# A change to a kernel

A Trainium2 kernel in raw Bass. Each change is traced through the code before it is run; then its result is given, and at the end why.

## The inputs

From the reference program:

~~~python
D_MODEL = 1024
BATCH = 1
SEQ = 256
DEPTH = 1
DEC_BATCH = 8
DEC_SEQ = 1
PAST_LEN = 256
PAGE_SIZE = 128
DA_HEADS = 4
DA_HD = 64
DA_WIDTH = DA_HEADS * 2 * DA_HD
SA_HEADS = 8
SA_HD = 64
SA_WIDTH = SA_HEADS * SA_HD
IDX_HEADS = 8
IDX_HD = 64
TOPK_MAX = 256
PEER_HEADS = 8
PEER_NKEYS = 128
PEER_N = PEER_NKEYS * PEER_NKEYS
PEER_QD = 256
PEER_TOPK = 16
PEER_BLOCK = 128
Q_BLOCK = 128
LN_EPS = 1e-5
RMS_EPS = 1e-5
ALPHA = (2.0 * DEPTH) ** 0.25
BETA = (8.0 * DEPTH) ** -0.25
_SPLITS = (DA_WIDTH, DA_WIDTH, DA_WIDTH, SA_WIDTH, SA_WIDTH, SA_WIDTH,
           IDX_HEADS * IDX_HD, IDX_HD, IDX_HEADS, D_MODEL, D_MODEL)
N_IN = sum(_SPLITS)
kernel_name = 'hybrid_diffattn_dsa_peer_step'
~~~

The reference program's inputs, by name, type and shape:

~~~text
x_prompt: float32 [1, 256, 1024]
x_sample: float32 [8, 1, 1024]
cache_da_k: float32 [1, 20, 128, 4, 2, 64]
cache_da_v: float32 [1, 20, 128, 4, 128]
cache_sa_k: float32 [1, 20, 128, 8, 64]
cache_sa_v: float32 [1, 20, 128, 8, 64]
cache_idx_k: float32 [1, 20, 128, 64]
page_table: int32 [8, 2]
w_in: float32 [1, 1024, 5704]
lambda_q1: float32 [1, 64]
lambda_k1: float32 [1, 64]
lambda_q2: float32 [1, 64]
lambda_k2: float32 [1, 64]
da_subln_g: float32 [1, 128]
w_a_up: float32 [1, 512, 1024]
w_b_up: float32 [1, 512, 1024]
w_out: float32 [1, 1024, 1024]
ln1_g: float32 [1, 1024]
ln1_b: float32 [1, 1024]
peer_wq: float32 [1, 1024, 2048]
peer_sub_keys: float32 [1, 8, 2, 128, 128]
peer_u: float32 [1, 16384, 1024]
peer_v: float32 [1, 16384, 1024]
ln2_g: float32 [1, 1024]
ln2_b: float32 [1, 1024]
~~~

## The kernel

This version passes the check below. Parts that the changes do not touch are left out, as marked.

~~~python
import math
from contextlib import ExitStack
import numpy as np
import concourse.bass as bass
import concourse.mybir as mybir
F32 = mybir.dt.float32
U32 = mybir.dt.uint32
I32 = mybir.dt.int32
ALU = mybir.AluOpType
ACT = mybir.ActivationFunctionType
AX = mybir.AxisListType
P = 128
D = 1024
DC = D // P
TP, TS = 256, 8
T = TP + TS
PAST = 256
PAGE = 128
PAGES = PAST // PAGE
KEYS = PAST + 1
HD = 64
SUBHEADS = 8
NSEL = 64
SCALE = HD ** -0.5
ALPHA = 2.0 ** 0.25
LAM_INIT = 0.8 - 0.6 * math.exp(0.0)
EPS = 1e-5
NEG = -1e30
TAKEN = -3e38
HC = 16
NK = 128
TOP = 16
TOKEN_TILES = [(0, P), (P, P), (TP, TS)]
QA, QS, QI, KA, KS, VA, VS, KI, WI, GA, GB = 0, 4, 8, 12, 16, 20, 24, 28, 29, 30, 38
Z_TILES, GATE_TILES = 30, 16
EARLY_GATES = 12
UP_AT = Z_TILES + GATE_TILES
OUT_AT = UP_AT + DC
WQ_AT = OUT_AT + DC
TILES = WQ_AT + HC
RING = 4
KV_TILES = KI + 1 - KA
C_IDENT, C_ONES, C_IOTA, C_IOTA16 = 0, P, 2 * P, 3 * P
C_EXPAND = C_IOTA16 + TOP
C_HEADROW = C_EXPAND + 64
C_DIAG = C_HEADROW + 64
C_PAIR = C_DIAG + TS
C_HEAD = C_PAIR + 4
CONSTS = C_HEAD + 8
B_SPARSE, B_CAUSAL = 4, 12
BIASES = 13
SMALL = 1736
SB_FIRST, SB_SECOND, SBIAS = 2 * KEYS, 2 * KEYS + 1, 2 * KEYS + 2
P_LN1G, P_LN1B, P_LN2G, P_LN2B, P_SUBLN, P_LAM, PARAMS = 0, 8, 16, 24, 32, 33, 37
SCORE_UNITS = [(0, 0, 0, 4), (0, 1, 0, 4), (1, 0, 0, 2), (1, 0, 2, 2), (1, 1, 0, 2), (1, 1, 2, 2)]
PT_TILES = [(0, 0), (1, 0), (1, 1)]
UNIT_ORDER = (["wi"] + [f"idx{u}" for u in range(6)] + ["v_diff0", "v_diff1", "v_sparse0", "v_sparse1"]
# ... lines 58 to 61 left out
UNIT = {name: n for n, name in enumerate(UNIT_ORDER)}
ROT, ROT_AT = 3, 5
RMS = 4 * T
def build_program(nc, x_t, weights, experts_u, experts_v, k_diff, k_sparse, k_idx, v_diff, v_sparse,
                  page_table, sub_keys, params, consts, alibi, sample_bias, kv_out, y_out):
    with ExitStack() as ctx:
        def region(name, words, dt=F32, parts=P):
            return ctx.enter_context(nc.sbuf_tensor(name, [parts, words], dt))
        names = """x_loaded consts_loaded params_loaded alibi_loaded table_loaded subkeys_loaded
            tiles_done z_even_free z_odd_free kv_stored y_stored
            unit_filled qpad_zero qpad_ready wi_ready lam_products lam_ready pool_chain dve_chain act_chain
# ... lines 73 to 75 left out
            samp_max samp_exp samp_attn pad_zero pad_filled out_sample_ready
            rms_square rms_recip rms_root up_b_filled up_b_free up_a_free merged out_free
            ln_stat ln_centred ln_square ln_recip ln_root ln_scaled ln_even ln_odd
            q_evac score_filled score_free u_done gelu_done route_ready route_exp gates_normed
            route_filled route_copied tok_ready rows_ready g_filled g_free g_applied
            v_filled acc_added acc_ready""".split()
        S = {n: ctx.enter_context(nc.semaphore(n)) for n in names}
        w_loaded = [ctx.enter_context(nc.semaphore(f"w_loaded{s}")) for s in range(RING)]
        v_loaded = [ctx.enter_context(nc.semaphore(f"v_loaded{s}")) for s in range(2)]
        k_loaded = [ctx.enter_context(nc.semaphore(f"k_loaded{s}")) for s in range(2)]
        vc_loaded = [ctx.enter_context(nc.semaphore(f"vc_loaded{s}")) for s in range(TS)]
        drained = [ctx.enter_context(nc.semaphore(f"drained{s}")) for s in range(ROT)]
        ring = region("ring", RING * D)
        xt = region("xt", DC * T)
        ht = region("ht", DC * T)
# ... lines 91 to 93 left out
        sbias = region("sbias", SBIAS)
        arena = region("arena", P * T)
        work = region("work", 8192)
        small = region("small", SMALL)
        class Carve:
            def __init__(self, of):
                self.of, self.at = of, 0
            def __call__(self, words):
                self.at += words
                return self.of[:, self.at - words:self.at]
# ... lines 104 to 125 left out
        gelu_all = arena[:, :].rearrange("p (b t) -> p b t", t=T)
# ... lines 127 to 134 left out
        pre = work[:, 0:DC * T].rearrange("p (c t) -> p c t", c=DC)
        squares = work[:, 8 * 384:8 * 384 + DC * T].rearrange("p (c t) -> p c t", c=DC)
        y_t = pre
        subk = work[:, 6144:8192].rearrange("p (n k) -> p n k", n=HC)
        route_val = work[:, 0:768].rearrange("p (g n k) -> p g n k", g=3, n=HC)
        route_idx = work[:, 768:1536].bitcast(U32).rearrange("p (g n k) -> p g n k", g=3, n=HC)
        route_idxf = work[:, 1536:2304].rearrange("p (g n k) -> p g n k", g=3, n=HC)
        cand = work[:, 3072:5120]
        onehot = work[:, 5120:7168]
        rest = [work[:, 7168 + 256 * n:7424 + 256 * n] for n in range(2)]
        p1 = work[:, 0:1024].rearrange("p (s k) -> p s k", s=8)
        p2 = work[:, 1024:2048].rearrange("p (s k) -> p s k", s=8)
        gtmp = work[:, 7168:8192].rearrange("p (q n) -> p q n", q=2)
        vring = [ring[:, :].rearrange("p (s n) -> p s n", s=4),
                 work[:, 3072:7168].rearrange("p (s n) -> p s n", s=4)]
        c = Carve(small)
        mx = c(32)
        sums = c(32)
# ... lines 153 to 159 left out
        phase = c.at
# ... lines 161 to 167 left out
        c.at = phase
        ln_mean, ln_root = c(T), c(T)
        c.at = phase
        up_tmp = [c(T), c(T)]
        c.at = phase
        q_sb = [c(T), c(T)]
        rest128 = [c(P) for _ in range(3)]
        c.at = phase
        top_val = c(3 * P).rearrange("p (g n) -> p g n", g=3)
        top_pos = c(P).bitcast(U32)
        pos_part = c(P).bitcast(U32)
        pos_f = c(P)
        first_id = c(3 * P).rearrange("p (g n) -> p g n", g=3)
        second_id = c(3 * P).rearrange("p (g n) -> p g n", g=3)
        denom = c(24).rearrange("p (g n) -> p g n", g=3)
        assert c.at <= SMALL, c.at
        slots = work[:, 2048:2048 + 3 * T].rearrange("p (n t) -> p n t", n=3)
        tok = work[:, 2048 + 3 * T:2048 + 3 * T + 24].rearrange("p (n t) -> p n t", n=3)
        h = ht[:, :].rearrange("p (c t) -> p c t", c=DC)
        acc = xt[:, :].rearrange("p (c t) -> p c t", c=DC)
        ident = cst[:, C_IDENT:C_IDENT + P]
        ones = cst[:, C_ONES:C_ONES + P]
        iota = cst[:, C_IOTA:C_IOTA + P]
        iota16 = cst[:, C_IOTA16:C_IOTA16 + TOP]
        psum = ctx.enter_context(nc.psum_tensor("psum", [P, 8, 512], F32))
        def bank(name):
            return psum[:, ROT_AT + UNIT[name] % ROT, :]
        def s_view(buf, qt):
            return (buf[:, 0:1024] if qt == 0 else buf[:, 1024:3072]).rearrange("p (m k) -> p m k", m=8)
        def of_unit(heads, unit):
            _, i, j0, n = unit
            return heads.rearrange("p (j i) k -> p i j k", i=2)[:, i, j0:j0 + n, :]
        def await_unit(eng, name):
            eng.wait_ge(S["unit_filled"], UNIT[name] + 1)
        def drain_unit(ins, name):
            ins.then_inc(drained[UNIT[name] % ROT], 1)
        def await_drained(eng, name):
            eng.wait_ge(drained[UNIT[name] % ROT], UNIT[name] // ROT + 1)
        class Chain:
            def __init__(self, eng, sem):
                self.eng, self.sem, self.n = eng, sem, 0
            def put(self, ins):
                self.n += 1
                ins.then_inc(self.sem, 1)
            def settle(self):
                self.eng.wait_ge(self.sem, self.n)
            def __call__(self, ins):
                self.put(ins)
                self.settle()
        uses = [len(range(s, TILES, RING)) for s in range(RING)]
        U_SLOT = TILES % RING
        block = ctx.enter_context(nc.Block())
        @block.sync
        def _(sp):
            sp.dma_start(xt[:, :], x_t).then_inc(S["x_loaded"], 16)
            for t in range(RING):
                sp.dma_start(ring[:, t * D:(t + 1) * D], weights[t]).then_inc(w_loaded[t], 16)
            def load_tile(i, s, t):
                sp.wait_ge(S["tiles_done"], t - RING + 1)
                sp.dma_start(ring[:, s * D:(s + 1) * D], weights[t]).then_inc(w_loaded[s], 16)
            with sp.Fori(1, TILES // RING) as i:
                for s in range(RING):
                    load_tile(i, s, i * RING + s)
            for t in range(TILES // RING * RING, TILES):
                load_tile(0, t % RING, t)
            for b in range(RING):
                s = (U_SLOT + b) % RING
                sp.wait_ge(S["tiles_done"], TILES - RING + b + 1)
                sp.dma_start(ring[:, s * D:(s + 1) * D], experts_u[b]).then_inc(w_loaded[s], 16)
            with sp.Fori(1, NK // RING) as i:
                for k in range(RING):
                    s = (U_SLOT + k) % RING
                    sp.wait_ge(S["u_done"], i * RING + k - RING + 1)
                    sp.dma_start(ring[:, s * D:(s + 1) * D], experts_u[i * RING + k]).then_inc(w_loaded[s], 16)
            sp.wait_ge(S["u_done"], NK)
            sp.dma_start(vring[0], experts_v[0:4].rearrange("b p n -> p b n")).then_inc(v_loaded[0], 16)
            sp.wait_ge(S["gates_normed"], 1)
            sp.dma_start(vring[1], experts_v[4:8].rearrange("b p n -> p b n")).then_inc(v_loaded[1], 16)
            with sp.Fori(1, NK // 8) as i:
                for q in range(2):
                    sp.wait_ge(S["v_filled"], (i * 2 + q - 1) * DC)
                    sp.dma_start(vring[q], experts_v[bass.ds(i * 8 + q * 4, 4)].rearrange("b p n -> p b n"))\
                        .then_inc(v_loaded[q], 16)
            for k in range(0, DC, 2):
                sp.wait_ge(S["ln_even"], DC // 2 + k // 2 + 1)
                sp.wait_ge(S["ln_odd"], DC // 2 + k // 2 + 1)
                sp.dma_start(y_out[:, k:k + 2, :], y_t[:, k:k + 2, :]).then_inc(S["y_stored"], 16)
            sp.wait_ge(S["y_stored"], 16 * DC // 2)
            sp.wait_ge(S["kv_stored"], 16)
        @block.gpsimd
        def _(pool):
# ... lines 259 to 262 left out
            def page_of(b, g):
                return pool.value_load(table[0:1, b * PAGES + g:b * PAGES + g + 1], min_val=0,
                                       max_val=k_idx.shape[0] - 1)
            def load_keys(b):
                buf, sem = kbuf[b % 2], k_loaded[b % 2]
                for g in range(PAGES):
                    page = page_of(b, g)
                    cols = slice(g * PAGE, (g + 1) * PAGE)
                    pool.dma_start(buf["diff"][:, :, cols], k_diff[bass.ds(page, 1)].rearrange("o p j k -> p (o j) k"))\
                        .then_inc(sem, 16)
                    pool.dma_start(buf["sparse"][:, :, cols], k_sparse[bass.ds(page, 1)].rearrange("o p j k -> p (o j) k"))\
                        .then_inc(sem, 16)
                    pool.dma_start(buf["idx"][:, cols], k_idx[bass.ds(page, 1)].rearrange("o p k -> p (o k)"))\
                        .then_inc(sem, 16)
            def load_values(b):
                for g in range(PAGES):
                    page = page_of(b, g)
                    for kind, cache in (("diff", v_diff), ("sparse", v_sparse)):
                        pool.dma_start(vbuf[b][kind][:, g, :], cache[bass.ds(page, 1)].rearrange("o p e -> p (o e)"))\
                            .then_inc(vc_loaded[b], 16)
# ... lines 283 to 318 left out
            with pool.Fori(0, 2) as i:
                for k in range(4):
                    n = i * 4 + k
                    pool.wait_ge(S["up_a_free"], 4 + n + 1)
                    pool.wait_ge(S["table_loaded"], 16)
                    m = merged[:, bass.ds(n, 1), :].rearrange("p o t -> p (o t)")
                    pool.tensor_tensor(m, m, up_tmp[k % 2], ALU.add).then_inc(S["merged"], 1)
            pool.wait_ge(S["gelu_done"], 4 + NK)
            pool.sem_inc(S["g_applied"], 2)
            with pool.Fori(0, T // 8) as i:
                for q in range(2):
                    pool.wait_ge(S["g_free"], 2 + i * 2 + q + 1)
                    pool.wait_ge(S["table_loaded"], 16)
                    cells = gelu_all[:, :, bass.ds(i * 8 + q * 4, 4)].rearrange("p b t -> p t b")
                    pool.tensor_tensor(cells, gtmp[:, q, :].rearrange("p (t b) -> p t b", t=4), cells, ALU.mult)\
                        .then_inc(S["g_applied"], 1)
        @block.scalar
        def _(act):
# ... lines 337 to 342 left out
            def evac_z(n, tile):
                act.wait_ge(S["tiles_done"], tile + 1)
                act.wait_ge(S["consts_loaded"], 16)
                act.activation(z[:, bass.ds(tile, 1), :].rearrange("p o t -> p (o t)"), psum[:, 0, 0:T], ACT.Copy)\
                    .then_inc(S["z_even_free"], 1)
# ... lines 348 to 361 left out
            def prompt_exp(kind, buf, col):
                for u, (qt, i, j0, n) in enumerate(SCORE_UNITS):
                    act.wait_ge(S[f"{kind}_max"], u + 1)
                    for m in range(2 * j0 + i, 2 * (j0 + n) + i, 2):
                        at = col + qt * 8 + m
                        row = s_view(buf, qt)[:, m, :]
                        act.activation(row, row, ACT.Exp, bias=mx[:, at:at + 1], accum_out=sums[:, at:at + 1])\
                            .then_inc(S[f"{kind}_exp"], 1)
            def sample_exp(n, kind):
                act.wait_ge(S["samp_max"], n + 1)
                act.activation(s_samp[kind][0:64, :], s_samp[kind][0:64, :], ACT.Exp,
                               bias=samp_small[0:64, n:n + 1], accum_out=samp_small[0:64, 2 + n:3 + n])\
                    .then_inc(S["samp_exp"], 1)
            def evac_gate(n):
                act.wait_ge(S["tiles_done"], Z_TILES + n + 1)
                act.activation(gate[:, n, :], psum[:, n % 2, 0:T], ACT.Sigmoid)\
                    .then_inc(S[("z_even_free", "z_odd_free")[n % 2]], 1)
            def evac_pt(kind, u):
                name = f"{kind}T{u}"
                await_unit(act, name)
                drain_unit(act.activation(pt[:, 4 * u:4 * u + 4, :].rearrange("p n q -> p (n q)"), bank(name), ACT.Copy), name)
            def evac_o(kind, u, dst):
                name = f"{kind}_o{u}"
                await_unit(act, name)
                drain_unit(act.activation(dst[:, 2 * u:2 * u + 2, 0:TP], bank(name).rearrange("p (j q) -> p j q", j=2),
                                          ACT.Copy), name)
# ... lines 388 to 419 left out
            def norm(n, src, dst, g, b):
                for k in range(DC):
                    act.wait_ge(S["ln_centred"], n * DC + k + 1)
                    act.activation(squares[:, k, :], src[:, k, :], ACT.Square).then_inc(S["ln_square"], 1)
                act.wait_ge(S["ln_recip"], n + 1)
                act.activation(ln_root, ln_root, ACT.Sqrt).then_inc(S["ln_root"], 1)
                for k in range(0, DC, 2):
                    act.wait_ge(S["ln_scaled"], n * DC + k + 1)
                    act.activation(dst[:, k, :], src[:, k, :], ACT.Identity, bias=par[:, b + k:b + k + 1],
                                   scale=par[:, g + k:g + k + 1]).then_inc(S["ln_even"], 1)
            act.wait_ge(S["params_loaded"], 16)
            norm(0, pre, h, P_LN1G, P_LN1B)
            act.sem_inc(S["q_evac"], 2)
            with act.Fori(0, HC // 4) as i:
                for k in range(4):
                    act.wait_ge(S["score_filled"], i * 4 + k + 1)
                    act.wait_ge(S["tiles_done"], WQ_AT + i * 4 + k + 1)
                    act.activation(q_sb[k % 2], psum[:, k % 2, 0:T], ACT.Copy).then_inc(S["q_evac"], 1)
            act.sem_inc(S["gelu_done"], 4)
            with act.Fori(0, NK // RING) as i:
                for k in range(RING):
                    act.wait_ge(S["u_done"], i * RING + k + 1)
                    act.wait_ge(S["consts_loaded"], 16)
                    act.activation(gelu_all[:, bass.ds(i * RING + k, 1), :].rearrange("p o t -> p (o t)"),
                                   psum[:, 4 + k, 0:T], ACT.Gelu).then_inc(S["gelu_done"], 1)
            act.wait_ge(S["route_ready"], 1)
            for n, (_, rows) in enumerate(TOKEN_TILES):
                act.activation(top_val[0:rows, n, :], top_val[0:rows, n, :], ACT.Exp).then_inc(S["route_exp"], 1)
            act.sem_inc(S["g_free"], 2)
            with act.Fori(0, T // 8) as i:
                for q in range(2):
                    act.wait_ge(S["g_applied"], i * 2 + q + 1)
                    act.wait_ge(S["g_filled"], 2 + i * 2 + q + 1)
                    act.activation(gtmp[:, q, :], psum[:, 4 + q, :], ACT.Copy).then_inc(S["g_free"], 1)
            norm(1, acc, y_t, P_LN2G, P_LN2B)
        @block.vector
        def _(dve):
            chain = Chain(dve, S["dve_chain"])
            dve.sem_inc(S["z_odd_free"], 1)
            dve.wait_ge(S["params_loaded"], 16)
            dve.tensor_tensor(lam[0:64, 0:2], par[0:64, P_LAM:P_LAM + 2], par[0:64, P_LAM + 2:P_LAM + 4], ALU.mult)\
                .then_inc(S["lam_products"], 1)
            with dve.Fori(0, Z_TILES // 2) as i:
                dve.wait_ge(S["tiles_done"], i * 2 + 2)
                dve.wait_ge(S["params_loaded"], 16)
                dve.tensor_copy(z[:, bass.ds(i * 2 + 1, 1), :].rearrange("p o t -> p (o t)"), psum[:, 1, 0:T])\
# ... lines 466 to 531 left out
            def reciprocals(kind, col):
                dve.wait_ge(S[f"{kind}_exp"], 16)
                chain(dve.reciprocal(recip[:, col:col + 16], sums[:, col:col + 16]))
# ... lines 535 to 592 left out
            def mean_squares(u, at, n):
                await_unit(dve, f"rms{u}")
                drain_unit(dve.tensor_scalar(s_diff[:, RMS + at:RMS + at + n], bank(f"rms{u}")[:, 0:n], 1.0 / P, EPS,
                                             ALU.mult, ALU.add), f"rms{u}")
                await_drained(dve, f"rms{u}")
            def rms_apply(t0, t1):
                o = o_diff[:, :, t0:t1]
                roots = s_diff[:, RMS + 4 * t0:RMS + 4 * t1].rearrange("p (j t) -> p j t", j=4)
                chain(dve.tensor_tensor(o, o, roots, ALU.mult))
                chain(dve.tensor_scalar(o, o, par[:, P_SUBLN:P_SUBLN + 1], 1.0 - LAM_INIT, ALU.mult, ALU.mult))
            def pick(n, name, mask, heads):
                await_unit(dve, name)
                drain_unit(dve.tensor_tensor(samp_rows[0:64, n, :].rearrange("p (h e) -> p h e", h=heads),
                                             bank(name)[0:64, :].rearrange("p (h e) -> p h e", h=heads),
                                             cst[0:64, mask:mask + heads].unsqueeze(2).to_broadcast([64, heads, 512 // heads]),
                                             ALU.mult), name)
# ... lines 609 to 634 left out
                def row(of, at):
                    return of[:, bass.ds(at, 1), :].rearrange("p o t -> p (o t)")
# ... lines 637 to 643 left out
                    dve.wait_ge(S["tiles_done"], UP_AT + n + 1)
# ... lines 645 to 651 left out
                    dve.wait_ge(S["tiles_done"], OUT_AT + n + 1)
# ... lines 653 to 655 left out
            def norm(n, src, dst, g, b):
                dve.wait_ge(S["ln_stat"], 2 * n + 1)
                chain(dve.tensor_scalar(ln_mean, psum[:, 6, 0:T], 1.0 / D, None, ALU.mult))
                for k in range(DC):
                    dve.tensor_tensor(src[:, k, :], src[:, k, :], ln_mean, ALU.subtract).then_inc(S["ln_centred"], 1)
                dve.wait_ge(S["ln_stat"], 2 * n + 2)
                chain(dve.tensor_scalar(ln_root, psum[:, 7, 0:T], 1.0 / D, EPS, ALU.mult, ALU.add))
                dve.reciprocal(ln_root, ln_root).then_inc(S["ln_recip"], 1)
                dve.wait_ge(S["ln_root"], n + 1)
                for k in range(DC):
                    dve.tensor_tensor(src[:, k, :], src[:, k, :], ln_root, ALU.mult).then_inc(S["ln_scaled"], 1)
                    if k % 2:
                        dve.wait_ge(S["ln_scaled"], n * DC + k + 1)
                        dve.tensor_scalar(dst[:, k, :], src[:, k, :], par[:, g + k:g + k + 1], par[:, b + k:b + k + 1],
                                          ALU.mult, ALU.add).then_inc(S["ln_odd"], 1)
            norm(0, pre, h, P_LN1G, P_LN1B)
            dve.sem_inc(S["score_free"], 2)
            for hc in range(HC):
# ... lines 674 to 683 left out
                for n in range(3):
                    last = dve.max_index(idx[n][:, 0:8], val[n][:, 0:8], scores[n])
                    if n == 2:
                        last.then_inc(S["score_free"], 1)
                chain.settle()
                for n in range(3):
                    chain.put(dve.max(val[n][:, 8:16], left[n]))
                chain.settle()
                for n in range(3):
                    chain.put(dve.max_index(idx[n][:, 8:16], val[n][:, 8:16], left[n]))
            chain.settle()
            dve.wait_ge(S["ln_even"], DC // 2)
            dve.wait_ge(S["ln_odd"], DC // 2)
            dve.tensor_scalar(xt[:, :], ht[:, :], ALPHA, None, ALU.mult).then_inc(S["acc_ready"], 1)
            for n, (_, r) in enumerate(TOKEN_TILES):
                chain(dve.tensor_copy(route_idxf[0:r, n], route_idx[0:r, n]))
                halves = route_val[0:r, n].rearrange("p (h c) k -> p h c k", c=2)
# ... lines 701 to 734 left out
            dve.sem_inc(S["route_ready"], 1)
# ... lines 736 to 741 left out
            dve.sem_inc(S["gates_normed"], 1)
            for n in range(3):
                dve.wait_ge(S["route_filled"], n + 1)
                dve.tensor_copy(slots[:, n, :], psum[:, 1 + n, 0:T]).then_inc(S["route_copied"], 1)
            dve.wait_ge(S["route_copied"], 3)
            dve.sem_inc(S["rows_ready"], 1)
            with dve.Fori(0, T // 8) as i:
                dve.wait_ge(S["rows_ready"], i * 2 + 1)
                dve.tensor_copy(tok, slots[:, :, bass.ds(i * 8, 8)]).then_inc(S["tok_ready"], 1)
                dve.wait_ge(S["tok_ready"], i + 1)
                for q in range(2):
                    dve.wait_ge(S["g_filled"], i * 2 + q + 1)
                    dve.tensor_tensor(p1[:, 4 * q:4 * q + 4, :], iota.unsqueeze(1).to_broadcast([P, 4, P]),
                                      tok[:, 0, 4 * q:4 * q + 4].unsqueeze(2).to_broadcast([P, 4, P]), ALU.is_equal)
                    for k in range(4 * q, 4 * q + 4):
                        last = dve.tensor_scalar(p2[:, k, :], iota, tok[:, 1, k:k + 1], tok[:, 2, k:k + 1],
                                                 ALU.is_equal, ALU.mult)
                    last.then_inc(S["rows_ready"], 1)
            dve.wait_ge(S["acc_ready"], 1)
            dve.sem_inc(S["acc_added"], DC)
            with dve.Fori(0, NK // 4) as g:
                for k in range(DC):
                    dve.wait_ge(S["acc_added"], g * DC + k + 1)
                    dve.wait_ge(S["v_filled"], g * DC + k + 1)
                    dve.tensor_tensor(acc[:, k, :], psum[:, k, 0:T], acc[:, k, :], ALU.add).then_inc(S["acc_added"], 1)
            dve.wait_ge(S["acc_added"], DC + NK // 4 * DC)
            norm(1, acc, y_t, P_LN2G, P_LN2B)
        @block.tensor
        def _(pe):
            def fill(name):
                n = UNIT[name]
                if n >= ROT:
                    pe.wait_ge(drained[n % ROT], n // ROT)
            def project(slot, loaded, out, moving, chunks=DC, first=0):
                if loaded is not None:
                    pe.wait_ge(w_loaded[slot], loaded)
                for k in range(chunks):
                    at = slot * D + (first + k) * P
                    last = pe.matmul(out, ring[:, at:at + P], moving(k), start=(k == 0), stop=(k == chunks - 1))
                return last
# ... lines 782 to 787 left out
                    project(s, 16 * i + 16, psum[:, s % 2, 0:T], lambda k: x[:, k, :]).then_inc(S["tiles_done"], 1)
# ... lines 789 to 791 left out
                    .then_inc(S["tiles_done"], 1)
# ... lines 793 to 825 left out
            def ring_use(t):
                return 16 * (t // RING + 1)
            def gate_tile(n):
                t = Z_TILES + n
                pe.wait_ge(banks_free[n % 2], Z_TILES // 2 + n // 2 + 1)
                project(t % RING, ring_use(t), psum[:, n % 2, 0:T], lambda k: x[:, k, :]).then_inc(S["tiles_done"], 1)
# ... lines 832 to 854 left out
            def transposes(kind, buf, heads, head_of):
                for u in range(heads * 3 // 4):
                    fill(f"{kind}T{u}")
                    for q in range(4):
                        h, (qt, kt) = (4 * u + q) // 3, PT_TILES[(4 * u + q) % 3]
                        last = pe.transpose(bank(f"{kind}T{u}")[:, q * P:(q + 1) * P],
                                            s_view(buf, qt)[:, head_of(h), kt * P:(kt + 1) * P], ident)
                    last.then_inc(S["unit_filled"], 1)
# ... lines 863 to 939 left out
                        .then_inc(S["tiles_done"], 1)
# ... lines 941 to 946 left out
                        .then_inc(S["tiles_done"], 1)
            def norm(n, src):
                for k in range(DC):
                    last = pe.matmul(psum[:, 6, 0:T], ones, src[:, k, :], start=(k == 0), stop=(k == DC - 1))
                last.then_inc(S["ln_stat"], 1)
                for k in range(DC):
                    pe.wait_ge(S["ln_square"], n * DC + k + 1)
                    last = pe.matmul(psum[:, 7, 0:T], ones, squares[:, k, :], start=(k == 0), stop=(k == DC - 1))
                last.then_inc(S["ln_stat"], 1)
# ... lines 956 to 961 left out
            pe.sem_inc(S["score_filled"], 2)
            with pe.Fori(0, HC // 4) as i:
                def sub_scores(k):
                    pe.wait_ge(S["q_evac"], 2 + i * 4 + k + 1)
                    pe.wait_ge(S["score_free"], i * 4 + k + 1)
                    for n, (t0, r) in enumerate(TOKEN_TILES):
                        last = pe.matmul(psum[0:r, 2 + k % 2, n * P:(n + 1) * P], q_sb[k % 2][:, t0:t0 + r],
                                         subk[:, bass.ds(i * 4 + k, 1), :].rearrange("p o n -> p (o n)"),
                                         start=True, stop=True)
                    last.then_inc(S["score_filled"], 1)
                for k in range(4):
                    t = WQ_AT + k
                    pe.wait_ge(S["q_evac"], i * 4 + k + 1)
                    project(t % RING, i * 16 + ring_use(t), psum[:, k % 2, 0:T], lambda c: h[:, c, :])\
                        .then_inc(S["tiles_done"], 1)
                    if k:
                        sub_scores(k - 1)
                sub_scores(3)
            with pe.Fori(0, NK // RING) as i:
                for k in range(RING):
                    s = (U_SLOT + k) % RING
                    pe.wait_ge(S["gelu_done"], i * RING + k + 1)
                    project(s, i * 16 + 16 * uses[s] + 16, psum[:, 4 + k, 0:T], lambda c: h[:, c, :])\
                        .then_inc(S["u_done"], 1)
            for n, src in enumerate((first_id, second_id, top_val)):
                pe.wait_ge(S["route_ready"], 1)
                if n == 2:
                    pe.wait_ge(S["gates_normed"], 1)
                for g, (t0, r) in enumerate(TOKEN_TILES):
                    last = pe.transpose(psum[:, 1 + n, t0:t0 + r], src[0:r, g, :], ident[0:r, 0:r])
                last.then_inc(S["route_filled"], 1)
            pe.wait_ge(S["gelu_done"], 4 + NK)
            pe.sem_inc(S["g_filled"], 2)
            with pe.Fori(0, T // 8) as i:
                for q in range(2):
                    pe.wait_ge(S["rows_ready"], 1 + i * 2 + q + 1)
                    pe.wait_ge(S["g_free"], i * 2 + q + 1)
                    for k in range(4):
                        last = pe.matmul(psum[:, 4 + q, k * P:(k + 1) * P], p1[:, 4 * q + k, :], p2[:, 4 * q + k, :],
                                         start=True, stop=True)
                    last.then_inc(S["g_filled"], 1)
            pe.wait_ge(S["g_applied"], 2 + T // 4)
            with pe.Fori(0, NK // 8) as i:
                for q in range(2):
                    for k in range(DC):
                        if k == 0:
                            pe.wait_ge(v_loaded[q], i * 16 + 16)
                        pe.wait_ge(S["acc_added"], i * 16 + q * 8 + k + 1)
                        for e in range(4):
                            last = pe.matmul(psum[:, k, 0:T], vring[q][:, e, k * P:(k + 1) * P],
                                             gelu_all[:, bass.ds(i * 8 + q * 4 + e, 1), :].rearrange("p o t -> p (o t)"),
                                             start=(e == 0), stop=(e == 3))
                        last.then_inc(S["v_filled"], 1)
            pe.wait_ge(S["acc_added"], DC + NK // 4 * DC)
            norm(1, acc)
def shape_constants():
    f = np.float32
    consts = np.zeros((P, CONSTS), f)
    consts[:, C_IDENT:C_IDENT + P] = np.eye(P, dtype=f)
    consts[:, C_ONES:C_ONES + P] = 1
    consts[:, C_IOTA:C_IOTA + P] = np.arange(P, dtype=f)
    consts[:, C_IOTA16:C_IOTA16 + TOP] = np.arange(TOP, dtype=f)
    for b in range(TS):
        for m in range(8):
            consts[b, C_EXPAND + b * 8 + m] = 1
            consts[m, C_HEADROW + b * 8 + m] = 1
            consts[b * 8 + m, C_DIAG + b] = 1
            consts[b * 8 + m, C_PAIR + m // 2] = 1
            consts[b * 8 + m, C_HEAD + m] = 1
    slopes = lambda n: [2.0 ** (-8.0 * (i + 1) / n) for i in range(n)]
    dist = (128 + np.arange(P)[:, None] - np.arange(256)[None, :]).astype(f)
    alibi = np.zeros((P, BIASES, 256), f)
    for n, s in enumerate(slopes(4) + slopes(8) + [0.0]):
        alibi[:, n] = np.where(dist >= 0, -f(s) * dist, f(NEG))
    gap = (PAST - np.arange(KEYS)).astype(f)
    sample = np.zeros((64, SBIAS), f)
    for row in range(64):
        m = row % 8
        sample[row, 0:KEYS] = -f(slopes(4)[m // 2]) * gap
        sample[row, KEYS:2 * KEYS] = -f(slopes(8)[m]) * gap
        sample[row, SB_FIRST + m % 2] = 1
    return consts, alibi.reshape(P, -1), sample
def kernel(x_prompt, x_sample, cache_da_k, cache_da_v, cache_sa_k, cache_sa_v, cache_idx_k, page_table,
# ... lines 1045 to 1052 left out
    at = np.cumsum([0, 512, 512, 512, 512, 512, 512, 512, 64, 8, 1024, 1024]).tolist()
# ... lines 1054 to 1082 left out
    for name, v in ins.items():
        v = np.ascontiguousarray(v)
        arrays[f"{name}_dram"] = v
        args[name] = nc.dram_tensor(f"{name}_dram", v.shape, mybir.dt.from_np(v.dtype), kind="ExternalInput").ap()
    for name, shape in outs.items():
        args[name] = nc.dram_tensor(f"{name}_dram", shape, F32, kind="ExternalOutput").ap()
# ... lines 1089 to 1094 left out
    for lo, hi, (bb, ss) in ((0, TP, (1, TP)), (TP, T, (TS, 1))):
        part = lambda t0, width: kv[lo:hi, t0 - KA:t0 - KA + 4].reshape(hi - lo, -1)[:, :width]
# ... lines 1097 to 1101 left out
~~~

## The check

Each version is built for the chip and then run in the instruction-level simulator with its race detector on. The run must end, and the outputs must be finite and agree with the reference within bounds. A version can fail by a data race, a semaphore race, a deadlock, NaN or inf, wrong values, a read of memory that it has not written, or a refusal by the build. The simulator fills memory that was never written with NaN and refuses most reads of bytes that still belong to an earlier tile.

## Change 1, to the kernel above

~~~diff
--- before.py
+++ after.py
@@ -4,6 +4,7 @@
 import concourse.bass as bass
 import concourse.mybir as mybir
 F32 = mybir.dt.float32
+F32R = mybir.dt.float32r
 U32 = mybir.dt.uint32
 I32 = mybir.dt.int32
 ALU = mybir.AluOpType
@@ -49,6 +50,7 @@
 CONSTS = C_HEAD + 8
 B_SPARSE, B_CAUSAL = 4, 12
 BIASES = 13
+ROUTED = 96
 SMALL = 1736
 SB_FIRST, SB_SECOND, SBIAS = 2 * KEYS, 2 * KEYS + 1, 2 * KEYS + 2
 P_LN1G, P_LN1B, P_LN2G, P_LN2B, P_SUBLN, P_LAM, PARAMS = 0, 8, 16, 24, 32, 33, 37
@@ -65,8 +67,14 @@
 def build_program(nc, x_t, weights, experts_u, experts_v, k_diff, k_sparse, k_idx, v_diff, v_sparse,
                   page_table, sub_keys, params, consts, alibi, sample_bias, kv_out, y_out):
     with ExitStack() as ctx:
+        map_at = {"next": 0}
+        base = -(-nc.sbuf_base // 32) * 32
         def region(name, words, dt=F32, parts=P):
-            return ctx.enter_context(nc.sbuf_tensor(name, [parts, words], dt))
+            map_at[name] = map_at["next"]
+            map_at["next"] += -(-words // 8) * 8
+            return nc.alloc_sbuf_tensor_at(name, [parts, words], dt, offset=base + 4 * map_at[name])
+        def rounded(name, over, at, words):
+            return nc.alloc_sbuf_tensor_at(name, [P, words], F32R, offset=base + 4 * (map_at[over] + at))
         names = """x_loaded consts_loaded params_loaded alibi_loaded table_loaded subkeys_loaded
             tiles_done z_even_free z_odd_free kv_stored y_stored
             unit_filled qpad_zero qpad_ready wi_ready lam_products lam_ready pool_chain dve_chain act_chain
@@ -76,12 +84,12 @@
             samp_max samp_exp samp_attn pad_zero pad_filled out_sample_ready
             rms_square rms_recip rms_root up_b_filled up_b_free up_a_free merged out_free
             ln_stat ln_centred ln_square ln_recip ln_root ln_scaled ln_even ln_odd
-            q_evac score_filled score_free u_done gelu_done route_ready route_exp gates_normed
-            route_filled route_copied tok_ready rows_ready g_filled g_free g_applied
-            v_filled acc_added acc_ready""".split()
+            q_evac score_filled score_free h_hi_made h_lo_made
+            u_hi_made u_hi_used u_lo_made u_done gelu_done route_ready route_exp gates_normed
+            route_filled route_copied tok_ready rows_ready g_filled g_free g_applied h_restored
+            v_hi_made v_hi_used v_lo_made cells_hi_made cells_split v_done v_filled acc_ready""".split()
         S = {n: ctx.enter_context(nc.semaphore(n)) for n in names}
         w_loaded = [ctx.enter_context(nc.semaphore(f"w_loaded{s}")) for s in range(RING)]
-        v_loaded = [ctx.enter_context(nc.semaphore(f"v_loaded{s}")) for s in range(2)]
         k_loaded = [ctx.enter_context(nc.semaphore(f"k_loaded{s}")) for s in range(2)]
         vc_loaded = [ctx.enter_context(nc.semaphore(f"vc_loaded{s}")) for s in range(TS)]
         drained = [ctx.enter_context(nc.semaphore(f"drained{s}")) for s in range(ROT)]
@@ -95,6 +103,12 @@
         arena = region("arena", P * T)
         work = region("work", 8192)
         small = region("small", SMALL)
+        h_hi = rounded("h_hi", "ht", 0, DC * T)
+        h_lo = rounded("h_lo", "work", 0, DC * T)
+        w_hi = rounded("w_hi", "xt", 0, 2 * D)
+        w_lo = rounded("w_lo", "work", 3648, 2 * D)
+        cells_hi = rounded("cells_hi", "work", 6144, 2 * T)
+        cells_lo = rounded("cells_lo", "work", 6144 + 2 * T, 2 * T)
         class Carve:
             def __init__(self, of):
                 self.of, self.at = of, 0
@@ -136,17 +150,13 @@
         squares = work[:, 8 * 384:8 * 384 + DC * T].rearrange("p (c t) -> p c t", c=DC)
         y_t = pre
         subk = work[:, 6144:8192].rearrange("p (n k) -> p n k", n=HC)
-        route_val = work[:, 0:768].rearrange("p (g n k) -> p g n k", g=3, n=HC)
-        route_idx = work[:, 768:1536].bitcast(U32).rearrange("p (g n k) -> p g n k", g=3, n=HC)
-        route_idxf = work[:, 1536:2304].rearrange("p (g n k) -> p g n k", g=3, n=HC)
-        cand = work[:, 3072:5120]
-        onehot = work[:, 5120:7168]
-        rest = [work[:, 7168 + 256 * n:7424 + 256 * n] for n in range(2)]
-        p1 = work[:, 0:1024].rearrange("p (s k) -> p s k", s=8)
-        p2 = work[:, 1024:2048].rearrange("p (s k) -> p s k", s=8)
-        gtmp = work[:, 7168:8192].rearrange("p (q n) -> p q n", q=2)
-        vring = [ring[:, :].rearrange("p (s n) -> p s n", s=4),
-                 work[:, 3072:7168].rearrange("p (s n) -> p s n", s=4)]
+        route_val = work[:, 2112:2880].rearrange("p (g n k) -> p g n k", g=3, n=HC)
+        route_idx = work[:, 2880:3648].bitcast(U32).rearrange("p (g n k) -> p g n k", g=3, n=HC)
+        route_idxf = work[:, 2880:3648].rearrange("p (g n k) -> p g n k", g=3, n=HC)
+        cand = onehot = work[:, 6144:8192]
+        rest = [sbias[:, 256 * n:256 * (n + 1)] for n in range(2)]
+        p1 = work[:, 6144:7168].rearrange("p (s k) -> p s k", s=8)
+        p2 = work[:, 7168:8192].rearrange("p (s k) -> p s k", s=8)
         c = Carve(small)
         mx = c(32)
         sums = c(32)
@@ -173,6 +183,8 @@
         q_sb = [c(T), c(T)]
         rest128 = [c(P) for _ in range(3)]
         c.at = phase
+        gtmp = c(8 * P).rearrange("p (q n) -> p q n", q=2)
+        c.at = phase
         top_val = c(3 * P).rearrange("p (g n) -> p g n", g=3)
         top_pos = c(P).bitcast(U32)
         pos_part = c(P).bitcast(U32)
@@ -181,10 +193,10 @@
         second_id = c(3 * P).rearrange("p (g n) -> p g n", g=3)
         denom = c(24).rearrange("p (g n) -> p g n", g=3)
         assert c.at <= SMALL, c.at
-        slots = work[:, 2048:2048 + 3 * T].rearrange("p (n t) -> p n t", n=3)
-        tok = work[:, 2048 + 3 * T:2048 + 3 * T + 24].rearrange("p (n t) -> p n t", n=3)
-        h = ht[:, :].rearrange("p (c t) -> p c t", c=DC)
-        acc = xt[:, :].rearrange("p (c t) -> p c t", c=DC)
+        slots = work[:, 2112:2112 + 3 * T].rearrange("p (n t) -> p n t", n=3)
+        tok = work[:, 2112 + 3 * T:2112 + 3 * T + 24].rearrange("p (n t) -> p n t", n=3)
+        h = xt[:, :].rearrange("p (c t) -> p c t", c=DC)
+        acc = ring[:, 0:DC * T].rearrange("p (c t) -> p c t", c=DC)
         ident = cst[:, C_IDENT:C_IDENT + P]
         ones = cst[:, C_ONES:C_ONES + P]
         iota = cst[:, C_IOTA:C_IOTA + P]
@@ -216,6 +228,11 @@
                 self.settle()
         uses = [len(range(s, TILES, RING)) for s in range(RING)]
         U_SLOT = TILES % RING
+        def expert_tile(i, k):
+            s = (U_SLOT + k) % RING
+            return ring[:, s * D:(s + 1) * D], w_loaded[s], 16 * (uses[s] + k // RING) + 16 + i * 16
+        def halves_of(buf, k, n):
+            return buf[:, (k % 2) * n:(k % 2 + 1) * n]
         block = ctx.enter_context(nc.Block())
         @block.sync
         def _(sp):
@@ -237,17 +254,17 @@
             with sp.Fori(1, NK // RING) as i:
                 for k in range(RING):
                     s = (U_SLOT + k) % RING
-                    sp.wait_ge(S["u_done"], i * RING + k - RING + 1)
+                    sp.wait_ge(S["u_lo_made"], 2 + i * RING + k - RING + 1)
                     sp.dma_start(ring[:, s * D:(s + 1) * D], experts_u[i * RING + k]).then_inc(w_loaded[s], 16)
-            sp.wait_ge(S["u_done"], NK)
-            sp.dma_start(vring[0], experts_v[0:4].rearrange("b p n -> p b n")).then_inc(v_loaded[0], 16)
-            sp.wait_ge(S["gates_normed"], 1)
-            sp.dma_start(vring[1], experts_v[4:8].rearrange("b p n -> p b n")).then_inc(v_loaded[1], 16)
-            with sp.Fori(1, NK // 8) as i:
-                for q in range(2):
-                    sp.wait_ge(S["v_filled"], (i * 2 + q - 1) * DC)
-                    sp.dma_start(vring[q], experts_v[bass.ds(i * 8 + q * 4, 4)].rearrange("b p n -> p b n"))\
-                        .then_inc(v_loaded[q], 16)
+            for b in range(RING):
+                s = (U_SLOT + b) % RING
+                sp.wait_ge(S["u_lo_made"], 2 + NK - RING + b + 1)
+                sp.dma_start(ring[:, s * D:(s + 1) * D], experts_v[b]).then_inc(w_loaded[s], 16)
+            with sp.Fori(1, NK // RING) as i:
+                for k in range(RING):
+                    s = (U_SLOT + k) % RING
+                    sp.wait_ge(S["v_lo_made"], 2 + i * RING + k - RING + 1)
+                    sp.dma_start(ring[:, s * D:(s + 1) * D], experts_v[i * RING + k]).then_inc(w_loaded[s], 16)
             for k in range(0, DC, 2):
                 sp.wait_ge(S["ln_even"], DC // 2 + k // 2 + 1)
                 sp.wait_ge(S["ln_odd"], DC // 2 + k // 2 + 1)
@@ -323,6 +340,19 @@
                     pool.wait_ge(S["table_loaded"], 16)
                     m = merged[:, bass.ds(n, 1), :].rearrange("p o t -> p (o t)")
                     pool.tensor_tensor(m, m, up_tmp[k % 2], ALU.add).then_inc(S["merged"], 1)
+            pool.wait_ge(S["h_hi_made"], 1)
+            pool.tensor_tensor(h_lo[:, :], xt[:, :], h_hi[:, :], ALU.subtract).then_inc(S["h_lo_made"], 1)
+            pool.sem_inc(S["u_lo_made"], 2)
+            with pool.Fori(0, NK // RING) as i:
+                for k in range(RING):
+                    raw, _, _ = expert_tile(i, k)
+                    pool.wait_ge(S["u_hi_made"], i * RING + k + 1)
+                    pool.wait_ge(S["u_done"], i * RING + k + 1)
+                    pool.tensor_tensor(halves_of(w_lo, k, D), raw, halves_of(w_hi, k, D), ALU.subtract)\
+                        .then_inc(S["u_lo_made"], 1)
+            pool.wait_ge(S["u_done"], 2 + NK)
+            pool.tensor_tensor(pre.rearrange("p c t -> p (c t)"), h_hi[:, :], h_lo[:, :], ALU.add)\
+                .then_inc(S["h_restored"], 1)
             pool.wait_ge(S["gelu_done"], 4 + NK)
             pool.sem_inc(S["g_applied"], 2)
             with pool.Fori(0, T // 8) as i:
@@ -435,22 +465,53 @@
                     act.wait_ge(S["score_filled"], i * 4 + k + 1)
                     act.wait_ge(S["tiles_done"], WQ_AT + i * 4 + k + 1)
                     act.activation(q_sb[k % 2], psum[:, k % 2, 0:T], ACT.Copy).then_inc(S["q_evac"], 1)
+            act.wait_ge(S["ln_odd"], DC // 2)
+            act.wait_ge(S["ln_even"], DC // 2)
+            act.activation(h_hi[:, :], xt[:, :], ACT.Copy).then_inc(S["h_hi_made"], 1)
+            def high_part(i, k):
+                raw, sem, count = expert_tile(i, k)
+                act.wait_ge(sem, count)
+                act.wait_ge(S["u_hi_used"], i * RING + k + 1)
+                act.wait_ge(S["u_lo_made"], i * RING + k + 1)
+                act.activation(halves_of(w_hi, k, D), raw, ACT.Copy).then_inc(S["u_hi_made"], 1)
+            def gelu(i, k):
+                act.wait_ge(S["u_done"], 2 + i * RING + k + 1)
+                act.wait_ge(S["consts_loaded"], 16)
+                act.activation(gelu_all[:, bass.ds(i * RING + k, 1), :].rearrange("p o t -> p (o t)"),
+                               psum[:, 4 + k, 0:T], ACT.Gelu).then_inc(S["gelu_done"], 1)
+            act.wait_ge(S["tiles_done"], TILES)
+            act.wait_ge(S["h_lo_made"], 1)
+            high_part(0, 0)
+            high_part(0, 1)
             act.sem_inc(S["gelu_done"], 4)
-            with act.Fori(0, NK // RING) as i:
+            with act.Fori(0, ROUTED // RING) as i:
                 for k in range(RING):
-                    act.wait_ge(S["u_done"], i * RING + k + 1)
-                    act.wait_ge(S["consts_loaded"], 16)
-                    act.activation(gelu_all[:, bass.ds(i * RING + k, 1), :].rearrange("p o t -> p (o t)"),
-                                   psum[:, 4 + k, 0:T], ACT.Gelu).then_inc(S["gelu_done"], 1)
+                    high_part(i, k + 2)
+                    gelu(i, k)
             act.wait_ge(S["route_ready"], 1)
             for n, (_, rows) in enumerate(TOKEN_TILES):
                 act.activation(top_val[0:rows, n, :], top_val[0:rows, n, :], ACT.Exp).then_inc(S["route_exp"], 1)
+            with act.Fori(ROUTED // RING, NK // RING - 1) as i:
+                for k in range(RING):
+                    high_part(i, k + 2)
+                    gelu(i, k)
+            for k in range(RING):
+                if k < RING - 2:
+                    high_part(NK // RING - 1, k + 2)
+                gelu(NK // RING - 1, k)
             act.sem_inc(S["g_free"], 2)
             with act.Fori(0, T // 8) as i:
                 for q in range(2):
                     act.wait_ge(S["g_applied"], i * 2 + q + 1)
                     act.wait_ge(S["g_filled"], 2 + i * 2 + q + 1)
                     act.activation(gtmp[:, q, :], psum[:, 4 + q, :], ACT.Copy).then_inc(S["g_free"], 1)
+            with act.Fori(0, NK // RING) as i:
+                for k in range(RING):
+                    raw, sem, count = expert_tile(i, k)
+                    act.wait_ge(sem, count + 16 * NK // RING)
+                    act.wait_ge(S["v_hi_used"], i * RING + k + 1)
+                    act.wait_ge(S["v_lo_made"], i * RING + k + 1)
+                    act.activation(halves_of(w_hi, k, D), raw, ACT.Copy).then_inc(S["v_hi_made"], 1)
             norm(1, acc, y_t, P_LN2G, P_LN2B)
         @block.vector
         def _(dve):
@@ -692,9 +753,6 @@
                 for n in range(3):
                     chain.put(dve.max_index(idx[n][:, 8:16], val[n][:, 8:16], left[n]))
             chain.settle()
-            dve.wait_ge(S["ln_even"], DC // 2)
-            dve.wait_ge(S["ln_odd"], DC // 2)
-            dve.tensor_scalar(xt[:, :], ht[:, :], ALPHA, None, ALU.mult).then_inc(S["acc_ready"], 1)
             for n, (_, r) in enumerate(TOKEN_TILES):
                 chain(dve.tensor_copy(route_idxf[0:r, n], route_idx[0:r, n]))
                 halves = route_val[0:r, n].rearrange("p (h c) k -> p h c k", c=2)
@@ -757,14 +815,29 @@
                         last = dve.tensor_scalar(p2[:, k, :], iota, tok[:, 1, k:k + 1], tok[:, 2, k:k + 1],
                                                  ALU.is_equal, ALU.mult)
                     last.then_inc(S["rows_ready"], 1)
-            dve.wait_ge(S["acc_ready"], 1)
-            dve.sem_inc(S["acc_added"], DC)
-            with dve.Fori(0, NK // 4) as g:
-                for k in range(DC):
-                    dve.wait_ge(S["acc_added"], g * DC + k + 1)
-                    dve.wait_ge(S["v_filled"], g * DC + k + 1)
-                    dve.tensor_tensor(acc[:, k, :], psum[:, k, 0:T], acc[:, k, :], ALU.add).then_inc(S["acc_added"], 1)
-            dve.wait_ge(S["acc_added"], DC + NK // 4 * DC)
+            dve.wait_ge(S["g_applied"], 2 + T // 4)
+            dve.sem_inc(S["v_lo_made"], 2)
+            with dve.Fori(0, NK // RING) as i:
+                for k in range(RING):
+                    raw, _, _ = expert_tile(i, k)
+                    cells = gelu_all[:, bass.ds(i * RING + k, 1), :].rearrange("p o t -> p (o t)")
+                    dve.wait_ge(S["v_done"], i * RING + k + 1)
+                    dve.wait_ge(S["params_loaded"], 16)
+                    dve.tensor_copy(halves_of(cells_hi, k, T), cells).then_inc(S["cells_hi_made"], 1)
+                    dve.wait_ge(S["cells_hi_made"], i * RING + k + 1)
+                    dve.wait_ge(S["params_loaded"], 16)
+                    dve.tensor_tensor(halves_of(cells_lo, k, T), cells, halves_of(cells_hi, k, T), ALU.subtract)\
+                        .then_inc(S["cells_split"], 1)
+                    dve.wait_ge(S["v_hi_made"], i * RING + k + 1)
+                    dve.tensor_tensor(halves_of(w_lo, k, D), raw, halves_of(w_hi, k, D), ALU.subtract)\
+                        .then_inc(S["v_lo_made"], 1)
+            dve.wait_ge(S["h_restored"], 1)
+            dve.wait_ge(S["v_lo_made"], 2 + NK)
+            for k in range(DC):
+                dve.wait_ge(S["v_filled"], k + 1)
+                dve.scalar_tensor_tensor(acc[:, k, :], pre[:, k, :], ALPHA, psum[:, k, 0:T], ALU.mult, ALU.add)\
+                    .then_inc(S["acc_ready"], 1)
+            dve.wait_ge(S["acc_ready"], DC)
             norm(1, acc, y_t, P_LN2G, P_LN2B)
         @block.tensor
         def _(pe):
@@ -977,12 +1050,24 @@
                     if k:
                         sub_scores(k - 1)
                 sub_scores(3)
+            pe.sem_inc(S["u_hi_used"], 2)
+            pe.sem_inc(S["u_done"], 2)
+            pe.wait_ge(S["h_lo_made"], 1)
+            def part(buf, k, n):
+                return buf[:, k * n:(k + 1) * n]
             with pe.Fori(0, NK // RING) as i:
                 for k in range(RING):
-                    s = (U_SLOT + k) % RING
+                    out, hi, lo = psum[:, 4 + k, 0:T], halves_of(w_hi, k, D), halves_of(w_lo, k, D)
                     pe.wait_ge(S["gelu_done"], i * RING + k + 1)
-                    project(s, i * 16 + 16 * uses[s] + 16, psum[:, 4 + k, 0:T], lambda c: h[:, c, :])\
-                        .then_inc(S["u_done"], 1)
+                    pe.wait_ge(S["u_hi_made"], i * RING + k + 1)
+                    for c in range(DC):
+                        pe.matmul(out, part(hi, c, P), part(h_hi, c, T), start=(c == 0), stop=False)
+                        last = pe.matmul(out, part(hi, c, P), part(h_lo, c, T), start=False, stop=False)
+                    last.then_inc(S["u_hi_used"], 1)
+                    pe.wait_ge(S["u_lo_made"], 2 + i * RING + k + 1)
+                    for c in range(DC):
+                        last = pe.matmul(out, part(lo, c, P), part(h_hi, c, T), start=False, stop=(c == DC - 1))
+                    last.then_inc(S["u_done"], 1)
             for n, src in enumerate((first_id, second_id, top_val)):
                 pe.wait_ge(S["route_ready"], 1)
                 if n == 2:
@@ -1000,19 +1085,39 @@
                         last = pe.matmul(psum[:, 4 + q, k * P:(k + 1) * P], p1[:, 4 * q + k, :], p2[:, 4 * q + k, :],
                                          start=True, stop=True)
                     last.then_inc(S["g_filled"], 1)
+            pe.sem_inc(S["v_hi_used"], 2)
+            pe.sem_inc(S["v_done"], 2)
             pe.wait_ge(S["g_applied"], 2 + T // 4)
-            with pe.Fori(0, NK // 8) as i:
-                for q in range(2):
-                    for k in range(DC):
-                        if k == 0:
-                            pe.wait_ge(v_loaded[q], i * 16 + 16)
-                        pe.wait_ge(S["acc_added"], i * 16 + q * 8 + k + 1)
-                        for e in range(4):
-                            last = pe.matmul(psum[:, k, 0:T], vring[q][:, e, k * P:(k + 1) * P],
-                                             gelu_all[:, bass.ds(i * 8 + q * 4 + e, 1), :].rearrange("p o t -> p (o t)"),
-                                             start=(e == 0), stop=(e == 3))
-                        last.then_inc(S["v_filled"], 1)
-            pe.wait_ge(S["acc_added"], DC + NK // 4 * DC)
+            def high_products(k, first=False):
+                hi, cells = halves_of(w_hi, k, D), [halves_of(m, k, T) for m in (cells_hi, cells_lo)]
+                for c in range(DC):
+                    for n in range(2):
+                        last = pe.matmul(psum[:, c, 0:T], part(hi, c, P), cells[n], start=(first and n == 0), stop=False)
+                last.then_inc(S["v_hi_used"], 1)
+            def contract(i, k, first=False):
+                pe.wait_ge(S["v_hi_made"], i * RING + k + 1)
+                pe.wait_ge(S["cells_split"], i * RING + k + 1)
+                high_products(k, first)
+                pe.wait_ge(S["v_lo_made"], 2 + i * RING + k + 1)
+                for c in range(DC):
+                    last = pe.matmul(psum[:, c, 0:T], part(halves_of(w_lo, k, D), c, P), halves_of(cells_hi, k, T),
+                                     start=False, stop=False)
+                last.then_inc(S["v_done"], 1)
+            for k in range(RING):
+                contract(0, k, first=(k == 0))
+            with pe.Fori(1, NK // RING - 1) as i:
+                for k in range(RING):
+                    contract(i, k)
+            for k in range(RING - 1):
+                contract(NK // RING - 1, k)
+            pe.wait_ge(S["v_hi_made"], NK)
+            pe.wait_ge(S["cells_split"], NK)
+            pe.wait_ge(S["v_lo_made"], 2 + NK)
+            high_products(RING - 1)
+            for c in range(DC):
+                pe.matmul(psum[:, c, 0:T], part(halves_of(w_lo, RING - 1, D), c, P), halves_of(cells_hi, RING - 1, T),
+                          start=False, stop=True).then_inc(S["v_filled"], 1)
+            pe.wait_ge(S["acc_ready"], DC)
             norm(1, acc)
 def shape_constants():
     f = np.float32
~~~

### Trace

1. Hunks in order.
- `F32R`, `ROUTED = 96` are new.
- `region` places tensors at explicit offsets. `rounded` lays F32R names over ht (h_hi), work (h_lo, w_lo, cells) and xt (w_hi).
- Semaphores: `acc_added` and `v_loaded` go, twelve names come.
- work is re-mapped: route_val 2112:2880, route_idx = route_idxf 2880:3648, cand = onehot 6144:8192, p1/p2 6144:8192. rest goes to sbias, gtmp to small.
- h moves to xt, acc to ring.
- SP streams experts_v through the ring. Pool makes h_lo and the U w_lo, then restores pre. ACT makes h_hi and w_hi.
- DVE splits the V cells, makes the V w_lo and adds the residual. PE does three-product matmuls and accumulates V over all eight banks.

2. Space and bounds. w_hi takes 2048 of xt's 2112 words; w_lo ends at 5696; cells_lo ends at 6144+1056 = 7200; rest takes 512 of SBIAS = 516. gtmp takes 1024 words from phase; the top_val carve takes 1560 and passes `assert c.at <= SMALL`. acc takes 2112 of 4096. Each region is padded to 8 words and no large buffer is added; some region lines are left out, so no exact total can be formed. Semaphores rise by a net nine.

3. Does h in xt overwrite x too early? `norm(0, pre, h, ...)` writes after `ln_scaled`, which follows ln_stat, so pre is already complete. Gate and projection reads of x precede on PE. The wq projections then read h from xt, and w_hi may overwrite it only after `act.wait_ge(S["tiles_done"], TILES)`, TILES = 46+8+8+16 = 78, and `h_lo_made`. That closes both the PE and the Pool reader.

4. h_hi and h_lo. ACT waits ln_odd 4 and ln_even 4 (its own even writes included), then copies xt to ht. Pool waits `h_hi_made` and writes h_lo over work 0:2112, the old pre. The last pre accesses are the scaled reads, complete with ln_even/ln_odd. PE waits `h_lo_made` before U. Other users of ht, if any, are in unprinted lines.

5. U counts, tile n. high_part needs u_hi_used >= n+1; the initial 2 makes that tile n-2's high products. u_lo_made >= n+1 means Pool's subtraction of n-2 is done, so w_hi's slot is free of both readers. Pool waits u_done >= n+1, which is PE finished with n-2's w_lo. For n=0 and n=1 the initial 2 satisfies them. For n=50: 51 = 2+49, tiles 0..48. The last, n=127, needs 128 = 2+126, tiles 0..125. Exact.

6. Could early `sem_inc` calls deceive? PE's increments are sequencer-only, but step 3's tiles_done wait guards the bytes. Pool's increment of u_lo_made comes after h_lo is issued; ACT waits h_lo_made separately.

7. Ring counts. U_SLOT = 2; uses are 20,20,19,19. expert_tile(0,0): slot 2, 16*19+16 = 320, the 20th load. expert_tile(i,4) adds 16, equal to expert_tile(i+1,0). V adds 16*128//4 = 512, 32 loads, correct; the last in slot 0 is 1344 = 16*84. SP's reload of tile n waits u_lo_made >= n-1 = 2+(n-4)+1, so Pool has read n-4, and Pool waited ACT's u_hi_made. First V loads wait 127+b, tile 124+b. The later V loads use v_lo_made with the same arithmetic. No two loads of one slot overlap the ACT wait on w_loaded.

8. Deadlock in U? ACT does high_part(n+2) before gelu(n). It needs PE's high part of n and Pool's low part of n, neither of which needs gelu(n): PE tile n needs gelu_done >= n+1 with initial 4, gelu of n-4. At n=96 ACT waits route_ready, set by DVE after scores already filled; route_exp comes after on ACT. PE stops at most a few tiles ahead and resumes. The split loop covers 0..95, 96..123, then the last four with k<2 high parts: tiles 126, 127. Complete.

9. Routing overlays. route_idx 2880:3648 overlaps squares from 3072; DVE writes it after score_filled, later on PE than the squares matmuls, which complete in program order. cand over subk starts after all sixteen score_filled waits. route_idxf converts in place, same word to same word. cand = onehot raises a question: is cand still needed when onehot is written? Lines 701-734 are left out; the chain orders DVE but the value lifetime is unseen. tok reaches 2928, over route_idx, only after routing ended.

10. gtmp over top_val and its neighbours. ACT's first write waits g_filled >= 3, a PE matmul after the three route transposes, and gates_normed had closed DVE's use. p1/p2 are DVE-written after routing, behind the chain's waits.

11. pre restoration. Pool waits u_done 2+NK, so PE no longer reads h_lo, and adds h_hi+h_lo in place at equal elements. Nothing else printed uses 0:2112 until DVE waits `h_restored`. The work re-map leaves that range free.

12. V loop. DVE enters after g_applied 68; ACT's g_free waits on g_filled lie behind it, so p1/p2 are finished when cells_hi is written. v_done >= n+1 frees n-2's cells and w_lo. ACT needs v_hi_used and v_lo_made >= n+1 likewise. The V w_hi over U data: ACT has passed all gelus, hence all u_done. The DVE read-after-write of cells_hi has its cells_hi_made wait.

13. PSUM. Bank 0 and banks 1-3 were drained before rows_ready work; 4-5 by gtmp copies, 6-7 by gelus. `start=(first and n == 0)` clears each bank once, on tile 0. One group per bank, so first_mm never clears another's bits, which the Trainium skill's PSUM page warns of. c increments v_filled per bank in order, while DVE reads only finished banks.

14. Tail. acc over ring waits `v_lo_made` 2+NK, which covers both raw readers. scalar_tensor_tensor has one PSUM input, which is legal. PE waits acc_ready 8 before norm writes bank 6. y_t over pre is written after those reads; squares over w_lo follow PE's centring sum.

15. Legality. ACT, Pool and DVE each write F32R outputs in SBUF; both matmul operands are F32R; N = 264 is within 512. No Pool instruction touches PSUM. Values: hi*hi + hi*lo + lo*hi drops only lo*lo. Alpha*h moves from the start to the end, added once.

16. Forecast. No fault is met in the printed lines. The riskiest new access is w_hi over xt, closed by tiles_done TILES with h_lo_made; the remaining doubts are cand = onehot in unseen lines and the builder's view of F32R. A pass is expected.

Verdict before the run: it passes the check (chance of passing: 75 in 100).

### Result

The version passed the check.

## Why change 1 passed

A near version failed with a data race:

~~~text
RaceCondition: Single-core race (core 0)
WRITE(w_hi_61) without proper synchronization with prior op READ(w_hi_61) which is Pool instruction #126, but this WRITE is only synchronized with Pool instructions through #125.
Prior Instruction I-941 :  PL TensorTensor wait:S[u_done]>=R[Pool_tmp_937] out=[dt.float32r@w_lo_62_set:[[2048, 128], [1, 1024]]] in=[dt.float32@ring_49_set+2048:[[4096, 128], [1, 1024]], dt.float32r@w_hi_61_set:[[2048, 128], [1, 1024]]] op=AluOpType.subtract  update:S[u_lo_made]++1
[cut]
~~~

From that version to this one (the hunks that bear on the fault; 3 others are left out):

~~~diff
--- before.py
+++ after.py
@@ -255,14 +255,14 @@
                 for k in range(RING):
                     s = (U_SLOT + k) % RING
-                    sp.wait_ge(S["u_lo_made"], i * RING + k - RING + 1)
+                    sp.wait_ge(S["u_lo_made"], 2 + i * RING + k - RING + 1)
                     sp.dma_start(ring[:, s * D:(s + 1) * D], experts_u[i * RING + k]).then_inc(w_loaded[s], 16)
             for b in range(RING):
                 s = (U_SLOT + b) % RING
-                sp.wait_ge(S["u_lo_made"], NK - RING + b + 1)
+                sp.wait_ge(S["u_lo_made"], 2 + NK - RING + b + 1)
                 sp.dma_start(ring[:, s * D:(s + 1) * D], experts_v[b]).then_inc(w_loaded[s], 16)
             with sp.Fori(1, NK // RING) as i:
                 for k in range(RING):
                     s = (U_SLOT + k) % RING
-                    sp.wait_ge(S["v_lo_made"], i * RING + k - RING + 1)
+                    sp.wait_ge(S["v_lo_made"], 2 + i * RING + k - RING + 1)
                     sp.dma_start(ring[:, s * D:(s + 1) * D], experts_v[i * RING + k]).then_inc(w_loaded[s], 16)
             for k in range(0, DC, 2):
@@ -343,4 +343,5 @@
             pool.wait_ge(S["h_hi_made"], 1)
             pool.tensor_tensor(h_lo[:, :], xt[:, :], h_hi[:, :], ALU.subtract).then_inc(S["h_lo_made"], 1)
+            pool.sem_inc(S["u_lo_made"], 2)
             with pool.Fori(0, NK // RING) as i:
                 for k in range(RING):
@@ -472,4 +473,5 @@
                 act.wait_ge(sem, count)
                 act.wait_ge(S["u_hi_used"], i * RING + k + 1)
+                act.wait_ge(S["u_lo_made"], i * RING + k + 1)
                 act.activation(halves_of(w_hi, k, D), raw, ACT.Copy).then_inc(S["u_hi_made"], 1)
             def gelu(i, k):
@@ -509,4 +511,5 @@
                     act.wait_ge(sem, count + 16 * NK // RING)
                     act.wait_ge(S["v_hi_used"], i * RING + k + 1)
+                    act.wait_ge(S["v_lo_made"], i * RING + k + 1)
                     act.activation(halves_of(w_hi, k, D), raw, ACT.Copy).then_inc(S["v_hi_made"], 1)
             norm(1, acc, y_t, P_LN2G, P_LN2B)
@@ -814,4 +817,5 @@
                     last.then_inc(S["rows_ready"], 1)
             dve.wait_ge(S["g_applied"], 2 + T // 4)
+            dve.sem_inc(S["v_lo_made"], 2)
             with dve.Fori(0, NK // RING) as i:
                 for k in range(RING):
@@ -1061,5 +1065,5 @@
                         last = pe.matmul(out, part(hi, c, P), part(h_lo, c, T), start=False, stop=False)
                     last.then_inc(S["u_hi_used"], 1)
-                    pe.wait_ge(S["u_lo_made"], i * RING + k + 1)
+                    pe.wait_ge(S["u_lo_made"], 2 + i * RING + k + 1)
                     for c in range(DC):
                         last = pe.matmul(out, part(lo, c, P), part(h_hi, c, T), start=False, stop=(c == DC - 1))
~~~

The riskiest reuse is the half of `w_hi` that ACT overwrites for expert tile n. Tile n-2 there had two readers: PE's high products and Pool's `tensor_tensor(halves_of(w_lo, k, D), raw, halves_of(w_hi, k, D), ALU.subtract)`.

`act.wait_ge(S["u_hi_used"], i * RING + k + 1)` covers only PE. In the near version that was the only wait for a reader of the slot. For n of 3 or more, ACT's preceding `gelu` is of tile n-3. Its `u_done` wait follows PE's wait on `u_lo_made`, so Pool was ordered only through n-3; for n = 2 no `gelu` comes first and no tile's subtraction was ordered. The message shows just this: Pool's read is #126 and the write is ordered "through #125". The part of the message shown does not print the writing instruction. In the printed code only ACT writes `w_hi`, and its V copies come after every `u_done`, so the write is ACT's `high_part`.

This version adds `act.wait_ge(S["u_lo_made"], i * RING + k + 1)`. With `pool.sem_inc(S["u_lo_made"], 2)`, n+1 means n-1 subtractions, tiles 0..n-2. The SP and PE waits gained the same 2.

The rule, from the message and the code: a buffer's writer must be ordered after every reader. The V loop has the same wait on `v_lo_made`, against DVE's subtraction; the message stops at U, so a V race without it is not run.

The trace in hindsight. The forecast was right. Step 5 decided it: it gave `w_hi` two readers and checked that u_lo_made at n+1 means Pool's subtraction of tile n-2. Recounted, n=50 gives 51 = 2+49, tiles 0..48, and n=127 gives 128 = 2+126, tiles 0..125. The closing choice of "w_hi over xt" as riskiest names another overlap than the near version's fault. Step 9 left the lifetime of `cand = onehot` to unseen lines and step 16 left F32R to the builder; the pass settles both for the check, not for the chip. Steps 2 to 4 also rest partly on left-out region lines and users.

To carry over. When a double-buffered operand gains a second reader on another engine, check that its writer is ordered after each reader's use of the tile two back, and that a seeded semaphore shifts every wait on it.
